# A change to a kernel

A Trainium2 kernel in Tile. Each change is traced through the code before it is run; then its result is given, and at the end why.

## The inputs

From the reference program:

~~~python
D_MODEL = 1024
BATCH = 1
SEQ = 512
DEPTH = 1
PLE_DIM = 256
ATTN_HEADS = 8
ATTN_KV_HEADS = 2
ATTN_HEAD_DIM = 64
ATTN_GROUPS = ATTN_HEADS // ATTN_KV_HEADS
WINDOW = 128
ATTN_BLOCK = 128
ROPE_THETA = 10000.0
DN_HEADS = 4
DN_HEAD_DIM = 128
DN_CONV = 4
DN_CHUNK = 64
D_FF = 4 * D_MODEL
EPS = 1e-6
ATTN_Q = ATTN_HEADS * ATTN_HEAD_DIM
ATTN_KV = ATTN_KV_HEADS * ATTN_HEAD_DIM
DN_W = DN_HEADS * DN_HEAD_DIM
MIX_WIDTH = ATTN_Q + DN_W
SPLIT_SIZES = (ATTN_Q, ATTN_KV, ATTN_KV, DN_W, DN_W, DN_W, DN_W, DN_HEADS, DN_HEADS)
D_IN = sum(SPLIT_SIZES)
CONV_CH = 3 * DN_W
RET_HEADS = 4
RET_DK = 128
RET_DV = 256
RET_CHUNK = 128
DIFF_HEADS = 4
DIFF_DK = 128
DIFF_DV = 256
Q_BLOCK = 128
N_GROUPS = 4
EXPERTS_PER_GROUP = 8
N_EXPERTS = 32
TOP_K = 2
D_EXPERT = 512
MOE_BLOCK = 128
RET_QK = 512
RET_V = 1024
DIFF_QK = 1024
DIFF_V = 1024
IN_OFFSETS = (512, 1024, 2048, 3072, 4096, 5120, 6144, 7168)
D_IN_2 = 8192
_drawn_inputs = setup_inputs
def setup_inputs(seed=0):
    out = dict(first_inputs(seed))
    for name, value in second_inputs(seed + 1).items():
        if name != "x":
            out[name + "_2"] = value
    return out
def setup_inputs(seed=0):
    import zlib
    import numpy as np
    out = dict(_drawn_inputs(seed))
    spreads = {}
    factors = {'sinks': 4.029,
     'norm_ple': 12.241,
     'lam_k2_2': 2.759,
     'diff_norm_2': 3.633,
     'b_router_expert_2': 3.697,
     'norm_final_2': 8.466,
     'b_router_group_2': 3.398}
    for name, (base, spread) in spreads.items():
        noise = np.random.default_rng([zlib.crc32(name.encode()), seed]).standard_normal(out[name].shape)
        drawn = base * np.exp(spread * noise) if base else spread * noise
        out[name] = __import__('jax').numpy.asarray(drawn.astype(out[name].dtype))
    for name, factor in factors.items():
        out[name] = (out[name] * factor).astype(out[name].dtype)
    return out
~~~

## The kernel

This version passes the check below. Parts that the changes do not touch are left out, as marked.

~~~python
from contextlib import ExitStack
import numpy as np
import concourse.bass as bass
import concourse.tile as tile
from concourse import mybir
from concourse._compat import with_exitstack
F32 = mybir.dt.float32
F32R = mybir.dt.float32r
I32 = mybir.dt.int32
AF = mybir.ActivationFunctionType
ALU = mybir.AluOpType
AX = mybir.AxisListType
PSUM = bass.MemoryType.PSUM
P = 128
S = 512
NT = S // P
D = 1024
KT = D // P
# ... lines 19 to 24 left out
_VECS = [("g_mix", 8), ("g_mlp", 8), ("g_ple", 8), ("g_fin", 8), ("g_mix2", 8), ("g_ffn2", 8),
         ("dn_norm", 1), ("diff_norm", 2), ("c", 8), ("conv", 48), ("lam", 4), ("sinks", 8),
         ("a_log", 16), ("dt_bias", 16), ("b_ada", 48), ("b_rt", 36)]
_VOFF = {}
_n = 0
for _k, _w in _VECS:
    _VOFF[_k] = (_n, _w)
    _n += _w
# ... lines 33 to 39 stand in the diff
def _offsets(spec):
    off, n = {}, 0
    for k, w in spec:
# ... lines 43 to 49 stand in the diff
    f32 = np.float32
    p = np.arange(P)[:, None]
    x = np.arange(P)[None, :]
    t = {}
    t["ident"] = (p == x).astype(f32)
    t["madd"] = np.where(p <= x, 0.0, NEG).astype(f32)
    lev = []
    for i in range(7):
        s = 1 << i
        lev.append(((x // (2 * s) == p // (2 * s)) & ((x // s) % 2 == 1) & ((p // s) % 2 == 0)).astype(f32))
    t["lev"] = np.concatenate(lev, 1)
# ... lines 61 to 66 left out
    t["cos1"] = np.cos(ang.astype(np.float64)).astype(f32)
    t["sin1"] = (np.sin(ang.astype(np.float64)) * sgn).astype(f32)
# ... lines 69 to 89 left out
    return {g: np.ascontiguousarray(np.concatenate([t[k].reshape(P, -1) for k, _ in spec], 1), f32)
            for g, spec in _GROUPS.items()}
# ... lines 92 to 99 left out
def _pack(I):
    A = {}
    I = {k: np.asarray(v) for k, v in I.items()}
    A["xT"] = np.ascontiguousarray(I["x"][0].T.reshape(KT, P, S).transpose(1, 0, 2)).reshape(P, -1)
    A["pT"] = np.ascontiguousarray(I["p"][0, 0].T.reshape(2, P, S).transpose(1, 0, 2)).reshape(P, -1)
    w = I["w_in"][0]
    aq, ak, av, dq, dk, dv, dz, db, da = np.split(w, np.cumsum([512, 128, 128, 512, 512, 512, 512, 4, 4])[:-1], axis=1)
    order = [0, 4, 1, 5, 2, 6, 3, 7]
    aq = aq.reshape(D, 8, 64)[:, order].reshape(D, 512)
    dba = np.concatenate([db, da, np.zeros((D, 120), w.dtype)], 1)
    A["w_in"] = _wt(np.concatenate([dba, av, dk, dq, dv, ak, aq, dz], 1))
    wo = I["w_o"][0]
    wo = np.concatenate([wo[:512].reshape(8, 64, D)[order].reshape(512, D), wo[512:]], 0)
    A["w_o"] = _wt(wo)
    A["w_up"] = _wt(I["w_up"][0])
    wd = I["w_down"][0]
    A["w_down"] = np.ascontiguousarray(
        wd.reshape(4, 8, P, 8, P).transpose(2, 0, 3, 1, 4)).reshape(P, -1)
    A["w_ple_gate"] = _wt(I["w_ple_gate"][0])
    A["w_ple_proj"] = _wt(I["w_ple_proj"][0])
    A["w_ada"] = np.ascontiguousarray(
        I["w_ada_2"][0].reshape(KT, P, 6, D).transpose(1, 2, 0, 3)).reshape(P, -1)
    w2 = I["w_in_2"][0]
    rq, rk, rv, rg, dq, dk, dv, gr, gd = np.split(w2, [512, 1024, 2048, 3072, 4096, 5120, 6144, 7168], axis=1)
    parts = []
    mv = lambda m: m.reshape(KT, P, 256).transpose(1, 0, 2).reshape(P, 2048)
    for h in range(4):
        c = slice(h * 256, (h + 1) * 256)
        parts += [_wt(dq[:, c]), _wt(dk[:, c]), mv(dv[:, c])]
    parts.append(_wt(gd))
    for h in range(4):
        b, c = slice(h * 128, (h + 1) * 128), slice(h * 256, (h + 1) * 256)
        parts += [_wt(rq[:, b]), _wt(rk[:, b]), mv(rv[:, c]), _wt(rg[:, c])]
    parts.append(_wt(gr))
    A["w_in2"] = np.ascontiguousarray(np.concatenate(parts, 1))
    A["w_diff_o"] = _wt(I["w_diff_o_2"][0])
    A["w_ret_o"] = _wt(I["w_ret_o_2"][0])
    A["w_out"] = _wt(I["w_out_2"][0])
    A["w_rt"] = np.ascontiguousarray(
# ... lines 139 to 144 left out
    A["w_exp"] = we
    v = {}
    v["g_mix"] = _col(I["norm_mix"][0])
# ... lines 148 to 152 left out
    v["dn_norm"] = _col(I["dn_norm"][0])
    v["diff_norm"] = _col(I["diff_norm_2"][0])
    v["c"] = _col(I["c_2"][0])
    v["conv"] = I["conv_w"][0].reshape(4, 12, P).transpose(2, 1, 0).reshape(P, 48)
    v["lam"] = np.stack([I["lam_q1_2"][0], I["lam_q2_2"][0], I["lam_k1_2"][0], I["lam_k2_2"][0]], 1)
    v["sinks"] = _bc(I["sinks"][0])
    v["a_log"] = _bc(np.tile(I["a_log"][0], 4))
    v["dt_bias"] = _bc(np.tile(I["dt_bias"][0], 4))
    v["b_ada"] = _col(I["b_ada_2"][0])
    v["b_rt"] = _bc(np.concatenate([I["b_router_group_2"][0], I["b_router_expert_2"][0]]))
    A["vecs"] = np.ascontiguousarray(np.concatenate([v[k].reshape(P, w_) for k, w_ in _VECS], 1))
    A["rows"] = np.ascontiguousarray(_bc(I["norm_final_2"]))
# ... lines 165 to 170 stand in the diff
        self.ctx, self.tc, self.nc, self.T = ctx, tc, tc.nc, T
        self.dbg = dbg or (lambda name, ap: None)
        self.cp = ctx.enter_context(tc.tile_pool(name="cp", bufs=1))
        self.ps = ctx.enter_context(tc.tile_pool(name="ps", bufs=4, space=PSUM))
        self.right = ctx.enter_context(ExitStack())
        self.wp = self.right.enter_context(self.pool("wp", "right"))
        self.hp = self.right.enter_context(self.pool("hp", "right"))
    def pool(self, name, side=None):
        return self.tc.tile_pool(name=name, bufs=1, side=side, reuse_waits="tile")
    def acc(self, name="acc"):
        return self.ps.tile([P, 512], F32, name=name, tag="acc", bufs=3)
    def pt(self, name="pt"):
        return self.ps.tile([P, 512], F32, name=name, tag="pt", bufs=5)
    def v(self, name, i=0, n=1):
        o = _VOFF[name][0]
        return self.vecs[:, o + i:o + i + n]
    def c(self, name, a=0, b=None):
# ... lines 188 to 195 stand in the diff
        if scale is None:
            nc.scalar.activation(hi, src, AF.Copy)
            nc.vector.tensor_sub(lo, src, hi.bitcast(F32))
        else:
            nc.scalar.activation(hi, src, AF.Identity, scale=scale)
# ... lines 201 to 207 stand in the diff
        self.split(hi, lo, raw)
        return hi, lo
    def wtile(self, name, i):
        return self.wchunk(self.T[name][:, i * 1024:(i + 1) * 1024])
    def mm3(self, ps, w, uh, ul, off=0, start=True, stop=True):
        nc = self.nc
        hi, lo = w
        n = len(uh)
        for k in range(n):
            ws = slice(off + k * P, off + (k + 1) * P)
            nc.tensor.matmul(ps, hi[:, ws], uh[k], start=(start and k == 0), stop=False)
            nc.tensor.matmul(ps, hi[:, ws], ul[k], start=False, stop=False)
            nc.tensor.matmul(ps, lo[:, ws], uh[k], start=False, stop=(stop and k == n - 1))
    def rsqrt(self, pool, src, m, scale, name):
        nc = self.nc
        ms = pool.tile([P, m], F32, name=name + "_ms", tag="rs_ms", bufs=2)
        r = pool.tile([P, m], F32, name=name + "_r", tag="rs_r", bufs=2)
        t = pool.tile([P, m], F32, name=name + "_t", tag="rs_t", bufs=2)
        o = pool.tile([P, m], F32, name=name, tag=name, bufs=1)
        nc.vector.tensor_scalar(ms, src, float(scale), EPS, op0=ALU.mult, op1=ALU.add)
        nc.scalar.activation(r, ms, AF.Ln)
        nc.scalar.activation(r, r, AF.Exp, scale=-0.5)
        nc.vector.tensor_mul(t, r, r)
        nc.vector.tensor_mul(t, t, ms)
        nc.vector.tensor_scalar(t, t, -0.5, 1.5, op0=ALU.mult, op1=ALU.add)
        nc.vector.tensor_mul(o, r, t)
        return o
    def rowsum(self, ps, acc):
        for j in range(NT):
            self.nc.tensor.matmul(ps[:, j:j + 1], acc[:, j * P:(j + 1) * P], self.ones[:, :1], start=True, stop=True)
    def rowbc(self, ps, col, n=NT):
        for j in range(n):
            self.nc.tensor.matmul(ps[:, j * P:(j + 1) * P], col[:, j:j + 1].to_broadcast([P, P]),
                                  self.c("ident"), start=True, stop=True)
    def transposes(self, ps, srcs, ident=None):
        for j, s in enumerate(srcs):
            self.nc.tensor.transpose(ps[:, j * P:(j + 1) * P], s, ident if ident is not None else self.c("ident"))
    def consts_in(self):
# ... lines 246 to 248 left out
        self.ct = {}
        self.load_consts(self.cp, "c0")
        self.ones = self.cp.tile([P, P], F32, name="ones")
        nc.gpsimd.memset(self.ones, 1.0)
    def u_tiles(self, n=KT):
        t = [[self.hp.tile([P, S], F32R, name=f"u{i}", tag="u", bufs=16) for i in range(n)] for _ in range(2)]
        return t
    def load_x(self):
        self.hT = [self.hp.tile([P, S], F32, name=f"hT{k}", tag="hT", bufs=KT) for k in range(KT)]
        for k in range(KT):
            self.nc.scalar.dma_start(self.hT[k], self.T["xT"][:, k * S:(k + 1) * S])
    def first(self):
        nc, tc, T = self.nc, self.tc, self.T
        self.load_x()
        self.mod = self.cp.tile([P, 48], F32, name="modT")
        self.w_rt = self.hp.tile([P, KT * 36], F32, name="w_rt")
        nc.scalar.dma_start(self.w_rt, T["w_rt"])
        self.mixer1()
        with ExitStack() as es:
            self.p2 = es.enter_context(self.pool("p2"))
            self.rope_tables()
            self.mlp()
# ... lines 271 to 279 stand in the diff
            self.split(uh[k], ul[k], self.hT[k], self.v(gname, k))
            sq = ss if k == 0 else tmp("sq")
            nc.scalar.activation(sq, self.hT[k], AF.Square)
            if k:
                nc.gpsimd.tensor_add(ss, ss, sq)
        ps = self.pt("ps_ss")
        self.rowsum(ps, ss)
        r = self.rsqrt(ap, ps[:, :NT], NT, 1.0 / D, "r_" + gname)
        pb = self.pt("ps_rb")
        self.rowbc(pb, r)
        rb = ap.tile([P, S], F32, name="rb")
        nc.scalar.activation(rb, pb, AF.Copy)
        return uh, ul, rb
    def mixer1(self):
# ... lines 294 to 303 stand in the diff
            gb = ap.tile([P, NT, 8], F32, name="gb")
            cosr, sinr = self.c("cos1"), self.c("sin1")
            nc.gpsimd.tensor_mul(cosr, cosr, rb)
            nc.gpsimd.tensor_mul(sinr, sinr, rb)
            def tile_(n):
                ps = self.acc()
                self.mm3(ps, self.wtile("w_in", n), uh, ul)
                return ps
            ps = tile_(0)
            t8 = tmp("t8")
            nc.vector.tensor_mul(t8[0:8, :], ps[0:8, :], rb[0:8, :])
# ... lines 315 to 318 left out
            G = self.gates(ap, gb)
            def conv(ps, ch, dst):
                xp = tmp("xp", S + 3)
                nc.gpsimd.memset(xp[:, 0:3], 0.0)
                nc.vector.tensor_mul(xp[:, 3:], ps, rb)
                y = tmp("cy")
                cw = lambda j: self.v("conv", ch * 4 + j)
                nc.scalar.activation(y, xp[:, 0:S], AF.Identity, scale=cw(0))
# ... lines 327 to 349 stand in the diff
                pv = self.pt("pv4")
                self.transposes(pv, [vT[:, c * P:(c + 1) * P] for c in range(NT)])
# ... lines 352 to 359 stand in the diff
            for i in range(5):
                ps = tile_(14 + i)
                rot = tmp("rot")
                for q in range(4):
                    s = q ^ 1
                    nc.scalar.activation(rot[q * 32:(q + 1) * 32, :], ps[s * 32:(s + 1) * 32, :], AF.Copy)
                o = big("aq")
                nc.vector.tensor_mul(o, ps, cosr)
# ... lines 368 to 388 stand in the diff
            for n in range(KT):
                ps = self.acc()
                self.mm3(ps, self.wtile("w_o", n), mh, ml)
                nc.vector.tensor_add(self.hT[n], self.hT[n], ps)
            for k in range(KT):
                self.dbg(f"h1_{k}", self.hT[k])
    def gates(self, ap, gb):
        nc = self.nc
        t = lambda n: ap.tile([P, NT, 4], F32, name=n)
        b_, a_ = gb[:, :, 0:4], gb[:, :, 4:8]
        v16 = lambda n: self.v(n, 0, 16).rearrange("p (c h) -> p c h", c=NT)
        beta = t("beta")
        nc.scalar.activation(beta, b_, AF.Exp, scale=-1.0)
        nc.vector.tensor_scalar_add(beta, beta, 1.0)
        nc.vector.reciprocal(beta, beta)
# ... lines 404 to 406 left out
        nc.scalar.activation(y, y, AF.Exp, scale=-1.0)
# ... lines 408 to 411 left out
        nc.vector.reciprocal(u, u)
        nc.vector.tensor_mul(d, d, u)
        nc.vector.tensor_add(y, y, d)
        nc.vector.scalar_tensor_tensor(y, x, 0.0, y, op0=ALU.max, op1=ALU.add)
        nc.scalar.activation(ea, v16("a_log"), AF.Exp)
        g = t("gg")
        nc.vector.scalar_tensor_tensor(g, y, -1.0, ea, op0=ALU.mult, op1=ALU.mult)
# ... lines 419 to 425 left out
        dl = ap.tile([P, 16], F32, name="dlast")
        nc.scalar.activation(dl, pl[:, 0:16], AF.Exp)
        kd = ap.tile([P, 16], F32, name="kdec")
        nc.vector.tensor_sub(kd, pl[:, 0:16], gc)
        nc.scalar.activation(kd, kd, AF.Exp)
        eg = ap.tile([P, 16], F32, name="egc")
        nc.scalar.activation(eg, gc, AF.Exp)
        bf = beta.rearrange("p c h -> p (c h)")
# ... lines 434 to 570 stand in the diff
        self.transposes(pv, [avT[:, c * P:(c + 1) * P] for c in range(NT)])
# ... lines 572 to 616 stand in the diff
            ap = es.enter_context(self.pool("mlp"))
            uh, ul, rb = self.norm_begin("g_mlp", ap)
            sc = ap.tile([P, KT], F32, name="silu_c")
            nc.scalar.activation(sc, self.v("c", 0, KT), AF.Silu)
            def ada(j):
                acc = ap.tile([P, D], F32, name="adac", bufs=2)
                for kk in range(KT // 2):
                    raw = ap.tile([P, 2 * D], F32, name="adaw", bufs=2)
                    o = (j * KT + 2 * kk) * D
                    nc.scalar.dma_start(raw, T["w_ada"][:, o:o + 2 * D])
                    for i in range(2):
                        k = 2 * kk + i
                        w = raw[:, i * D:(i + 1) * D]
                        if k == 0:
                            nc.vector.tensor_scalar_mul(acc, w, sc[:, 0:1])
                        else:
                            nc.vector.scalar_tensor_tensor(acc, w, sc[:, k:k + 1], acc, op0=ALU.mult, op1=ALU.add)
                pm = self.pt("pmod")
                for b in range(KT):
                    nc.tensor.matmul(pm[:, b:b + 1], acc[:, b * P:(b + 1) * P], self.ones[:, :1], start=True,
                                     stop=True)
                nc.vector.tensor_add(self.mod[:, j * KT:(j + 1) * KT], pm[:, 0:KT], self.v("b_ada", j * KT, KT))
            for c in range(4):
                ah, al = [], []
                for i in range(KT):
                    n = c * KT + i
                    ps = self.acc()
                    self.mm3(ps, self.wtile("w_up", n), uh, ul)
                    t = ap.tile([P, S], F32, name="relu", tag="tmp", bufs=6)
                    nc.vector.scalar_tensor_tensor(t, ps, 0.0, rb, op0=ALU.max, op1=ALU.mult)
                    nc.scalar.activation(t, t, AF.Square)
                    h = ap.tile([P, S], F32R, name="ah", tag="act", bufs=20)
                    l = ap.tile([P, S], F32R, name="al", tag="act", bufs=20)
                    self.split(h, l, t)
                    ah.append(h)
                    al.append(l)
# ... lines 653 to 655 left out
                for n in range(KT):
                    ps = self.acc()
                    self.mm3(ps, self.wtile("w_down", c * KT + n), ah, al)
                    nc.vector.tensor_add(self.hT[n], self.hT[n], ps)
            for k in range(KT):
                self.dbg(f"h2_{k}", self.hT[k])
            self.dbg("mod", self.mod)
    def ple(self):
        nc, tc, T = self.nc, self.tc, self.T
        with ExitStack() as es:
            ap = es.enter_context(self.pool("ple"))
            p = ap.tile([P, 2 * S], F32, name="pT")
            nc.scalar.dma_start(p, T["pT"])
            p2 = [ap.tile([P, 2 * S], F32R, name=f"p_{i}") for i in range(2)]
            self.split(p2[0], p2[1], p)
            ph, pl = [[t[:, k * S:(k + 1) * S] for k in range(2)] for t in p2]
            uh, ul, rb = self.norm_begin("g_ple", ap)
            tmp = lambda n: ap.tile([P, S], F32, name=n, tag="tmp", bufs=6)
            s1 = ap.tile([P, S], F32, name="s1")
            s2 = ap.tile([P, S], F32, name="s2")
            for n in range(KT):
                if n % 4 == 0:
                    wp = self.wtile("w_ple_proj", n // 4)
                pp = self.acc()
                self.mm3(pp, wp, ph, pl, off=(n % 4) * 2 * P)
                ps = self.acc()
                self.mm3(ps, self.wtile("w_ple_gate", n), uh, ul)
                g = tmp("gate")
                nc.vector.tensor_mul(g, ps, rb)
                nc.scalar.activation(g, g, AF.Sigmoid)
                nc.vector.tensor_mul(g, g, pp)
                nc.vector.tensor_add(self.hT[n], self.hT[n], g)
                for st, kw in ((s1, {}), (s2, dict(scale=self.v("g_fin", n)))):
                    q = st if n == 0 else tmp("sq")
                    nc.scalar.activation(q, self.hT[n], AF.Square, **kw)
                    if n:
                        nc.gpsimd.tensor_add(st, st, q)
                self.dbg(f"h3_{n}", self.hT[n])
            ps = self.pt("ps_s12")
            self.rowsum(ps, s1)
            self.rowsum(ps[:, NT:], s2)
            r1 = self.rsqrt(ap, ps[:, :NT], NT, 1.0 / D, "r_fin")
# ... lines 698 to 700 left out
            r2 = self.rsqrt(ap, m, NT, 1.0 / D, "r_mix2")
            nc.vector.tensor_mul(r2, r2, r1)
            rbs = []
            for r in (r1, r2):
                pb = self.pt("ps_rb")
                self.rowbc(pb, r)
                t = ap.tile([P, S], F32, name="rb12", bufs=2)
                nc.scalar.activation(t, pb, AF.Copy)
                rbs.append(t)
# ... lines 710 to 712 left out
            nc.vector.scalar_tensor_tensor(gm, sc1, 1.0, gm, op0=ALU.add, op1=ALU.mult)
            uh, ul = self.u_tiles()
            for k in range(KT):
                t = tmp("u2")
                nc.vector.scalar_tensor_tensor(t, self.hT[k], gm[:, k:k + 1], rbs[1], op0=ALU.mult, op1=ALU.mult)
                nc.scalar.activation(uh[k], t, AF.Identity, bias=sh1[:, k:k + 1])
                nc.vector.scalar_tensor_tensor(ul[k], t, sh1[:, k:k + 1], uh[k].bitcast(F32), op0=ALU.add,
                                               op1=ALU.subtract)
            for k in range(KT):
                nc.vector.scalar_tensor_tensor(self.hT[k], self.hT[k], self.v("g_fin", k), rbs[0], op0=ALU.mult,
                                               op1=ALU.mult)
            self.u2 = (uh, ul)
            for k in range(KT):
                self.dbg(f"x2_{k}", self.hT[k])
                self.dbg(f"u2h_{k}", uh[k])
                self.dbg(f"u2l_{k}", ul[k])
    def rope_tables(self):
        nc = self.nc
        self.load_consts(self.p2, "c3")
        self.cs = self.p2.tile([P, S], F32, name="cs2")
        self.sn = self.p2.tile([P, S], F32, name="sn2")
        with ExitStack() as es:
# ... lines 735 to 745 left out
            for _ in range(6):
                m, e = np.frexp(rest)
                part = float(np.ldexp(np.round(m * 256.0), int(e) - 8))
# ... lines 749 to 757 left out
    def mixer2(self):
        nc, tc, T = self.nc, self.tc, self.T
        uh, ul = self.u2
        H = 4
        scale = float(128.0 ** -0.5)
        with ExitStack() as es:
            ap = es.enter_context(self.pool("m2"))
            tmp = lambda n: ap.tile([P, S], F32, name=n, tag="tmp", bufs=6)
            big = lambda n: ap.tile([P, S], F32, name=n, tag="g", bufs=8)
            outs = lambda: [[ap.tile([P, S], F32R, name=f"o{i}", tag="o", bufs=16) for i in range(KT)]
                            for _ in range(2)]
            col = lambda n, m=4: ap.tile([P, m], F32, name=n, bufs=2)
            merged = [ap.tile([P, S], F32, name=f"mg{k}") for k in range(KT)]
            pos = [0]
            def tile_():
                ps = self.acc()
                self.mm3(ps, self.wtile("w_in2", pos[0]), uh, ul)
                pos[0] += 1
                return ps
# ... lines 777 to 803 left out
            def weighted(v, w, oh, ol, scales, mults):
                pn = self.pt("ps_hn")
                os_ = []
                for e in range(2):
                    po = self.pt("po")
# ... lines 809 to 811 left out
                    sq = tmp("sq")
# ... lines 813 to 824 left out
                pb = self.pt("ps_hb")
# ... lines 826 to 834 left out
            ls = ap.tile([P, 2], F32, name="lams")
# ... lines 836 to 847 left out
            for h in range(H):
# ... lines 849 to 851 left out
                aT = ap.tile([P, NT, S], F32, name="aT", tag="aT", bufs=2)
                for n in range(NT):
                    nk = (n + 1) * P
                    mx, se = col("dmx", 2), col("dse", 2)
# ... lines 856 to 862 left out
                    for c in range(2):
                        nc.scalar.activation(s[c][:, :nk], s[c][:, :nk], AF.Exp, bias=mx[:, c:c + 1], scale=scale,
                                             accum_out=se[:, c:c + 1])
# ... lines 866 to 870 left out
                    pp = self.pt("pdt")
# ... lines 872 to 952 left out
    def eload(self, src):
# ... lines 954 to 956 left out
        raw = pool.tile([P, 2048], F32, name="eraw", bufs=self.rawp.count(pool))
# ... lines 958 to 974 left out
    def norm_rows(self, ap):
# ... lines 976 to 978 left out
        for k in range(KT):
            sq = ss if k == 0 else sp("sq")
# ... lines 981 to 983 left out
        ps = self.pt("ps_ss")
        self.rowsum(ps, ss)
        r = self.rsqrt(ap, ps[:, :NT], NT, 1.0 / D, "r_ffn")
        pb = self.pt("ps_rb")
# ... lines 988 to 1005 left out
        for t in range(NT):
            for b in range(2):
                row = sp("h2row")
                pp = self.acc("ph2")
# ... lines 1010 to 1012 left out
    def rows_x1(self):
        nc = self.nc
        for t in range(NT):
            for b in range(2):
                pp = self.acc("px1")
                self.transposes(pp, [self.hT[4 * b + k][:, t * P:(t + 1) * P] for k in range(4)])
                nc.scalar.activation(self.x1[:, t, b * 512:(b + 1) * 512], pp, AF.Copy)
    def route(self, ap):
# ... lines 1021 to 1105 left out
        pb = self.pt("pslot")
# ... lines 1107 to 1123 left out
    def fetch(self, i, idx):
# ... lines 1125 to 1130 left out
        for b in range(2):
            px = self.pt("pxT")
# ... lines 1133 to 1144 left out
    def block(self, x, raw, ia, iw):
        nc, mo = self.nc, self.mo
        w = [self.econv(raw(c)) for c in range(6)]
        hs = []
# ... lines 1149 to 1155 left out
        pa = self.pt("paT")
# ... lines 1157 to 1160 left out
        for b in range(2):
# ... lines 1162 to 1164 left out
            dst = y[:, b * 512:(b + 1) * 512]
# ... lines 1166 to 1172 left out
    def experts(self):
        nc, tc, T = self.nc, self.tc, self.T
        def raw(e):
# ... lines 1176 to 1226 left out
def kernel_body(ctx, tc, T, out, dbg=None, stop=None):
# ... lines 1228 to 1242 left out
~~~

## The check

Each version is built for the chip and then run in the instruction-level simulator with its race detector on. The run must end, and the outputs must be finite and agree with the reference within bounds. A version can fail by a data race, a semaphore race, a deadlock, NaN or inf, wrong values, a read of memory that it has not written, or a refusal by the build. The simulator fills memory that was never written with NaN and refuses most reads of bytes that still belong to an earlier tile. Tile gives a tile its slot at its first write; tiles of one tag take their slots in the order in which the code first writes them, while other ready work may be reordered; a deadlock over slots is found when the kernel is built. The race detector takes semaphore waits and drains, with what follows from them, as order. Queue order serves between TensorE's matmuls and transposes, except in the row-tile case below; on another engine it does not order a compute instruction's write after an earlier compute instruction's read, whatever the distance. It also counts as data races, when nothing orders them, two engines on one PSUM bank and 32-partition quadrant, reads included; two matmuls from different row tiles of one tiling mode into one bank and quadrant; and two Pool instructions in which different Q7 cores both read or both write the same 16 partitions, the cores being counted from each operand's start partition. A wait on an engine's compute instruction covers its earlier compute instructions. Most reads of SBUF or PSUM bytes last written under another tensor's name are refused, padding included.

## Change 1, to the kernel above

~~~diff
--- before.py
+++ after.py
@@ -33,7 +33,8 @@
 NVEC = _n
 _CONSTS0 = [("ident", 128)]
 _CONSTS1 = [("madd", 128), ("lev", 7 * 128), ("utri", 128), ("sel_last", 128), ("mask_s", 256)]
-_CONSTSR = [("cos1", 512), ("sin1", 512)]
+_CONSTSR = [("cos1", 512)]
+_CONSTSS = [("sin1", 512)]
 _CONSTS3 = [("mask_d", 512), ("ret", 4 * 512), ("freq", 1), ("rsign", 1)]
 _CONSTS2 = [("iota_slot", S), ("iota_x", 96), ("iota_e", 32), ("strict", 128), ("iota_g", 4),
             ("tokval", 16)]
@@ -43,7 +44,7 @@
         off[k] = (n, w)
         n += w
     return off, n
-_GROUPS = {"c0": _CONSTS0, "c1": _CONSTS1, "cr": _CONSTSR, "c3": _CONSTS3, "c2": _CONSTS2}
+_GROUPS = {"c0": _CONSTS0, "c1": _CONSTS1, "cr": _CONSTSR, "cs": _CONSTSS, "c3": _CONSTS3, "c2": _CONSTS2}
 _COFF = {g: _offsets(spec) for g, spec in _GROUPS.items()}
 _CGRP = {k: g for g, spec in _GROUPS.items() for k, _ in spec}
 def _const_tables():
@@ -165,6 +166,19 @@
     A["pos"] = np.ascontiguousarray(_bc(I["positions_2"][0]))
     A.update(_const_tables())
     return A
+def _chain(*gens):
+    for g in gens:
+        yield from g
+def _zip(*gens):
+    gens = list(gens)
+    while gens:
+        for g in list(gens):
+            try:
+                next(g)
+            except StopIteration:
+                gens.remove(g)
+                continue
+            yield
 class K:
     def __init__(self, ctx, tc, T, out, dbg=None):
         self.out = out
@@ -188,8 +202,8 @@
         g = _CGRP[name]
         o, w = _COFF[g][0][name]
         return self.ct[g][:, o + a:o + (w if b is None else b)]
-    def load_consts(self, pool, g):
-        self.ct[g] = pool.tile([P, _COFF[g][1]], F32, name="ct_" + g)
+    def load_consts(self, pool, g, **kw):
+        self.ct[g] = pool.tile([P, _COFF[g][1]], F32, name="ct_" + g, **kw)
         self.nc.scalar.dma_start(self.ct[g], self.T[g])
     def split(self, hi, lo, src, scale=None):
         nc = self.nc
@@ -201,7 +215,7 @@
             nc.vector.scalar_tensor_tensor(lo, src, scale, hi.bitcast(F32), op0=ALU.mult, op1=ALU.subtract)
     def wchunk(self, ap):
         nc = self.nc
-        raw = self.wp.tile([P, 1024], F32, name="wraw", bufs=3)
+        raw = self.wp.tile([P, 1024], F32, name="wraw", bufs=2)
         hi = self.wp.tile([P, 1024], F32R, name="whi", bufs=3)
         lo = self.wp.tile([P, 1024], F32R, name="wlo", bufs=3)
         nc.sync.dma_start(raw, ap)
@@ -271,9 +285,9 @@
             self.ple()
             self.mixer2()
         self.moe()
-    def norm_begin(self, gname, ap):
-        nc = self.nc
-        tmp = lambda n: ap.tile([P, S], F32, name=n, tag="tmp", bufs=6)
+    def norm_begin(self, gname, ap, nb=6):
+        nc = self.nc
+        tmp = lambda n: ap.tile([P, S], F32, name=n, tag="tmp", bufs=nb)
         uh, ul = self.u_tiles()
         ss = tmp("ss")
         for k in range(KT):
@@ -294,10 +308,11 @@
         nc, tc, T = self.nc, self.tc, self.T
         with ExitStack() as es:
             ap = es.enter_context(self.pool("m1"))
-            tmp = lambda n, w=S: ap.tile([P, w], F32, name=n, tag="tmp", bufs=6)
+            tmp = lambda n, w=S: ap.tile([P, w], F32, name=n, tag="tmp", bufs=5)
             big = lambda n: ap.tile([P, S], F32, name=n, tag="g", bufs=10)
-            uh, ul, rb = self.norm_begin("g_mix", ap)
-            self.load_consts(ap, "cr")
+            uh, ul, rb = self.norm_begin("g_mix", ap, 5)
+            self.load_consts(ap, "cr", tag="g", bufs=10)
+            self.load_consts(ap, "cs", tag="g", bufs=10)
             self.load_consts(ap, "c1")
             qkv = {n: ap.tile([P, 4, S], F32, name=n) for n in ("kT", "qT")}
             vb = ap.tile([P, 4, NT, P], F32, name="vb")
@@ -327,23 +342,6 @@
                 for j in range(1, 4):
                     nc.vector.scalar_tensor_tensor(y, xp[:, j:j + S], cw(j), y, op0=ALU.mult, op1=ALU.add)
                 nc.scalar.activation(dst, y, AF.Silu)
-            for nm, n0, ch0 in (("kT", 2, 4), ("qT", 6, 0)):
-                t = qkv[nm]
-                pn = self.pt("ps_l2")
-                for h in range(4):
-                    conv(tile_(n0 + h), ch0 + h, t[:, h, :])
-                    sq = tmp("sq")
-                    nc.scalar.activation(sq, t[:, h, :], AF.Square)
-                    for j in range(NT):
-                        nc.tensor.matmul(pn[:, h * NT + j:h * NT + j + 1], sq[:, j * P:(j + 1) * P],
-                                         self.ones[:, :1], start=True, stop=True)
-                r = self.rsqrt(ap, pn[:, :16], 16, 1.0, "r_" + nm)
-                if nm == "qT":
-                    nc.vector.tensor_scalar_mul(r, r, float(128.0 ** -0.5))
-                for h in range(4):
-                    pb = self.pt("ps_l2b")
-                    self.rowbc(pb, r[:, h * NT:(h + 1) * NT])
-                    nc.vector.tensor_mul(t[:, h, :], t[:, h, :], pb)
             for h in range(4):
                 vT = tmp("vT")
                 conv(tile_(10 + h), 8 + h, vT)
@@ -352,8 +350,23 @@
                 beta = G["beta"].rearrange("p (c h) -> p h c", h=4)[:, h, :]
                 nc.vector.tensor_mul(vb[:, h], pv.rearrange("p (c d) -> p c d", c=NT),
                                      beta.unsqueeze(2).to_broadcast([P, NT, P]))
-            self.dbg("kT", qkv["kT"])
-            self.dbg("qT", qkv["qT"])
+            pn = self.pt("ps_l2")
+            for i, (nm, n0, ch0) in enumerate((("kT", 2, 4), ("qT", 6, 0))):
+                t = qkv[nm]
+                for h in range(4):
+                    conv(tile_(n0 + h), ch0 + h, t[:, h, :])
+                    sq = tmp("sq")
+                    nc.gpsimd.tensor_mul(sq, t[:, h, :], t[:, h, :])
+                    o = (4 * i + h) * NT
+                    self.rowsum(pn[:, o:], sq)
+            r = self.rsqrt(ap, pn[:, :32], 32, 1.0, "r_qk")
+            nc.vector.tensor_scalar_mul(r[:, 16:32], r[:, 16:32], float(128.0 ** -0.5))
+            for i, nm in enumerate(("kT", "qT")):
+                for h in range(4):
+                    pb = self.pt("ps_l2b")
+                    o = (4 * i + h) * NT
+                    self.rowbc(pb, r[:, o:o + NT])
+                    nc.vector.tensor_mul(qkv[nm][:, h, :], qkv[nm][:, h, :], pb)
             avT = big("avT")
             nc.vector.tensor_mul(avT, tile_(1), rb)
             aq = []
@@ -368,21 +381,33 @@
                 nc.gpsimd.tensor_mul(rot, rot, sinr)
                 nc.vector.tensor_add(o, o, rot)
                 aq.append(o)
-            oT = self.delta(ap, qkv["kT"], qkv["qT"], vb, G, big)
             mh, ml = self.u_tiles(4)
-            self.sliding(ap, aq[0], aq[1:], avT, mh, ml)
+            oT = [big("oT") for _ in range(4)]
             z = []
-            for i in range(4):
-                t = tmp("zt")
-                nc.vector.tensor_mul(t, tile_(19 + i), rb)
-                o = big("z")
-                nc.scalar.activation(o, t, AF.Silu)
-                nc.gpsimd.tensor_scalar_mul(o, o, self.v("dn_norm"))
-                z.append(o)
+            slide = self.sliding(ap, aq[0], aq[1:], avT, mh, ml, tmp)
+            work = self.delta(ap, qkv["kT"], qkv["qT"], vb, G, oT)
+            def gate():
+                for i in range(4):
+                    o = big("z")
+                    ps = self.acc()
+                    w = self.wtile("w_in", 19 + i)
+                    for part in range(4):
+                        self.mm3(ps, w, uh[2 * part:2 * part + 2], ul[2 * part:2 * part + 2], off=2 * part * P,
+                                 start=(part == 0), stop=(part == 3))
+                        if part < 3:
+                            yield
+                    nc.vector.tensor_mul(o, ps, rb)
+                    z.append(o)
+                    yield
+            fill = _chain(slide, gate())
+            for _ in work:
+                next(fill, None)
+            for _ in fill:
+                pass
             dh, dl = self.u_tiles(4)
             self.delta_out(ap, oT, z, dh, dl, tmp)
+            self.load_x()
             mh, ml = mh + dh, ml + dl
-            self.load_x()
             for k in range(KT):
                 self.dbg(f"mh{k}", mh[k])
                 self.dbg(f"ml{k}", ml[k])
@@ -434,137 +459,147 @@
         be = ap.tile([P, 16], F32, name="begc")
         nc.vector.tensor_mul(be, bf, eg)
         return dict(beta=bf, gc=gc, dl=dl, kd=kd, be=be)
-    def delta(self, ap, kT, qT, vb, G, big):
+    def delta(self, ap, kT, qT, vb, G, oT):
         nc = self.nc
         H = 4
         r4 = lambda t: t.rearrange("p (h c) -> p h c", h=H)
         bch = lambda cols: cols.unsqueeze(2).to_broadcast([P, H, P])
-        S_ = None
-        oT = [big("oT") for _ in range(H)]
         ident4 = self.c("ident").unsqueeze(1).to_broadcast([P, H, P])
-        for c in range(NT):
+        lv = lambda i: self.c("lev", i * P, (i + 1) * P).unsqueeze(1).to_broadcast([P, H, P])
+        w = lambda n, b: ap.tile([P, H, P], F32, name=n, bufs=b)
+        y = lambda n: self.hp.tile([P, H, P], F32, name=n, tag="hT", bufs=KT)
+        x = lambda n: ap.tile([P, H, P], F32, name=n, tag="dw", bufs=5)
+        done = {}
+        def each(ps, f):
+            for h in range(H):
+                a, b = f(h)
+                nc.tensor.matmul(ps[:, h * P:(h + 1) * P], a, b, start=True, stop=True)
+        def prep(c):
             sl = slice(c * P, (c + 1) * P)
-            w = lambda n, b=2: ap.tile([P, H, P], F32, name=n, bufs=b)
-            y = lambda n: self.hp.tile([P, H, P], F32, name=n, tag="hT", bufs=KT)
-            x = lambda n: ap.tile([P, H, P], F32, name=n, tag="dw", bufs=6)
             col = lambda n: G[n][:, c * 4:(c + 1) * 4]
             pg = self.pt("pg4")
             self.rowbc(pg, col("gc"), 4)
             eg = x("eg")
             nc.scalar.activation(eg, r4(pg), AF.Exp)
+            qg = y("qg")
+            nc.gpsimd.tensor_mul(qg, qT[:, :, sl], eg)
             dt = x("dt")
             for h in range(H):
                 nc.vector.scalar_tensor_tensor(dt[:, h, :], pg[:, h * P:(h + 1) * P], col("gc")[:, h:h + 1],
                                                self.c("madd"), op0=ALU.subtract, op1=ALU.add)
             nc.scalar.activation(dt, dt, AF.Exp)
+            yield
+            pq = self.pt("pq4")
+            each(pq, lambda h: (kT[:, h, sl], qT[:, h, sl]))
+            aT = y("aT")
+            nc.vector.tensor_mul(aT, r4(pq), dt)
             pb = self.pt("pb4")
             self.rowbc(pb, col("beta"), 4)
-            db = x("db")
-            nc.vector.tensor_mul(db, r4(pb), dt)
+            nc.vector.tensor_mul(dt, r4(pb), dt)
+            yield
             pk = self.pt("pk4")
-            pq = self.pt("pq4")
-            for h in range(H):
-                hs = slice(h * P, (h + 1) * P)
-                nc.tensor.matmul(pk[:, hs], kT[:, h, sl], kT[:, h, sl], start=True, stop=True)
-                nc.tensor.matmul(pq[:, hs], kT[:, h, sl], qT[:, h, sl], start=True, stop=True)
-            lt = y("lt")
-            nc.vector.tensor_mul(lt, r4(pk), db)
-            aT = y("aT")
-            nc.vector.tensor_mul(aT, r4(pq), dt)
-            qg = y("qg")
-            nc.gpsimd.tensor_mul(qg, qT[:, :, sl], eg)
+            each(pk, lambda h: (kT[:, h, sl], kT[:, h, sl]))
+            lt = w("lt", 2)
+            nc.vector.tensor_mul(lt, r4(pk), dt)
+            yield
             pk2 = self.pt("pkt4")
             self.transposes(pk2, [kT[:, h, sl] for h in range(H)])
-            kb, kd = y("kb"), w("kd")
+            kb, kd = w("kb", 2), w("kd", 3)
             nc.vector.tensor_mul(kb, r4(pk2), bch(col("be")))
             nc.vector.tensor_mul(kd, r4(pk2), bch(col("kd")))
-            lv = lambda i: self.c("lev", i * P, (i + 1) * P).unsqueeze(1).to_broadcast([P, H, P])
-            U = w("U", 4)
+            U = w("U", 3)
             l1 = x("ls")
-            nc.gpsimd.tensor_mul(l1, lt, lv(0))
+            nc.vector.tensor_mul(l1, lt, lv(0))
             nc.vector.tensor_sub(U, ident4, l1)
+            yield
             pT = self.pt("pT4")
             self.transposes(pT, [U[:, h, :] for h in range(H)])
-            Tm = w("Tm", 4)
+            Tm = w("Tm", 3)
             nc.scalar.activation(Tm, r4(pT), AF.Copy)
             for i in range(1, 7):
                 ls = x("ls")
                 nc.gpsimd.tensor_mul(ls, lt, lv(i))
+                yield
                 pa = self.pt("pa4")
-                for h in range(H):
-                    nc.tensor.matmul(pa[:, h * P:(h + 1) * P], ls[:, h, :], Tm[:, h, :], start=True, stop=True)
+                each(pa, lambda h: (ls[:, h, :], Tm[:, h, :]))
                 A = x("A")
                 nc.scalar.activation(A, r4(pa), AF.Copy)
-                p2 = self.pt("pu4")
-                for h in range(H):
-                    nc.tensor.matmul(p2[:, h * P:(h + 1) * P], A[:, h, :], U[:, h, :], start=True, stop=True)
+                yield
                 if i < 6:
                     p1 = self.pt("pt4")
-                    for h in range(H):
-                        nc.tensor.matmul(p1[:, h * P:(h + 1) * P], U[:, h, :], A[:, h, :], start=True, stop=True)
-                    T2 = w("Tm", 4)
+                    each(p1, lambda h: (U[:, h, :], A[:, h, :]))
+                    T2 = w("Tm", 3)
                     nc.vector.tensor_sub(T2, Tm, r4(p1))
                     Tm = T2
-                U2 = w("U", 4)
+                p2 = self.pt("pu4")
+                each(p2, lambda h: (A[:, h, :], U[:, h, :]))
+                U2 = w("U", 3)
                 nc.vector.tensor_sub(U2, U, r4(p2))
                 U = U2
+            yield
             pu = self.pt("pu")
-            pw = self.pt("pw")
-            for h in range(H):
-                hs = slice(h * P, (h + 1) * P)
-                nc.tensor.matmul(pu[:, hs], U[:, h, :], vb[:, h, c, :], start=True, stop=True)
+            each(pu, lambda h: (U[:, h, :], vb[:, h, c, :]))
+            us = w("uw", 4)
+            nc.scalar.activation(us, r4(pu), AF.Copy)
+            wT = None
+            if c:
+                pw = self.pt("pw")
+                each(pw, lambda h: (kb[:, h, :], U[:, h, :]))
+                wT = w("uw", 4)
+                nc.scalar.activation(wT, r4(pw), AF.Copy)
+            done[c] = (us, wT, qg, aT, kd)
+            yield
+        state = [None]
+        def scan(c):
+            sl = slice(c * P, (c + 1) * P)
+            us, wT, qg, aT, kd = done.pop(c)
+            S0 = state[0]
+            vn = us
+            if c:
+                px = self.pt("px")
+                each(px, lambda h: (wT[:, h, :], S0[:, h, :]))
+                nc.vector.tensor_sub(vn, us, r4(px))
+            yield
+            if c < NT - 1:
+                psn = self.pt("psn")
+                each(psn, lambda h: (kd[:, h, :], vn[:, h, :]))
+                S1 = w("St", 2)
                 if c:
-                    nc.tensor.matmul(pw[:, hs], kb[:, h, :], U[:, h, :], start=True, stop=True)
-            vn = x("vn")
-            if c:
-                us, wT = x("us"), x("wT")
-                nc.scalar.activation(us, r4(pu), AF.Copy)
-                nc.scalar.activation(wT, r4(pw), AF.Copy)
-                px = self.pt("px")
-                for h in range(H):
-                    nc.tensor.matmul(px[:, h * P:(h + 1) * P], wT[:, h, :], S_[:, h, :], start=True, stop=True)
-                nc.vector.tensor_sub(vn, us, r4(px))
-            else:
-                nc.scalar.activation(vn, r4(pu), AF.Copy)
+                    for h in range(H):
+                        nc.vector.scalar_tensor_tensor(S1[:, h, :], S0[:, h, :], G["dl"][:, c * 4 + h:c * 4 + h + 1],
+                                                       psn[:, h * P:(h + 1) * P], op0=ALU.mult, op1=ALU.add)
+                else:
+                    nc.vector.tensor_copy(S1, r4(psn))
+                state[0] = S1
             po = self.pt("po")
             for h in range(H):
                 hs = slice(h * P, (h + 1) * P)
                 if c:
-                    nc.tensor.matmul(po[:, hs], S_[:, h, :], qg[:, h, :], start=True, stop=False)
+                    nc.tensor.matmul(po[:, hs], S0[:, h, :], qg[:, h, :], start=True, stop=False)
                 nc.tensor.matmul(po[:, hs], vn[:, h, :], aT[:, h, :], start=(c == 0), stop=True)
             for h in range(H):
                 nc.scalar.activation(oT[h][:, sl], po[:, h * P:(h + 1) * P], AF.Copy)
-            if c < NT - 1:
-                psn = self.pt("psn")
-                for h in range(H):
-                    nc.tensor.matmul(psn[:, h * P:(h + 1) * P], kd[:, h, :], vn[:, h, :], start=True, stop=True)
-                S2 = w("St", 2)
-                if c:
-                    for h in range(H):
-                        nc.vector.scalar_tensor_tensor(S2[:, h, :], S_[:, h, :], col("dl")[:, h:h + 1],
-                                                       psn[:, h * P:(h + 1) * P], op0=ALU.mult, op1=ALU.add)
-                else:
-                    nc.vector.tensor_copy(S2, r4(psn))
-                S_ = S2
-        return oT
+            yield
+        yield from _zip(prep(0), prep(1))
+        yield from _zip(prep(2), prep(3), _chain(scan(0), scan(1)))
+        yield from _chain(scan(2), scan(3))
     def delta_out(self, ap, oT, z, dh, dl, tmp):
         nc = self.nc
         H = 4
         pn = self.pt("ps_on")
         for h in range(H):
             sq = tmp("sq")
-            nc.scalar.activation(sq, oT[h], AF.Square)
-            for j in range(NT):
-                nc.tensor.matmul(pn[:, h * NT + j:h * NT + j + 1], sq[:, j * P:(j + 1) * P], self.ones[:, :1],
-                                 start=True, stop=True)
+            nc.gpsimd.tensor_mul(sq, oT[h], oT[h])
+            self.rowsum(pn[:, h * NT:], sq)
         r = self.rsqrt(ap, pn[:, :16], 16, 1.0 / P, "r_o")
         for h in range(H):
-            nc.gpsimd.tensor_mul(z[h], oT[h], z[h])
+            nc.scalar.activation(z[h], z[h], AF.Silu)
+            nc.vector.scalar_tensor_tensor(z[h], z[h], self.v("dn_norm"), oT[h], op0=ALU.mult, op1=ALU.mult)
             pb = self.pt("ps_ob")
             self.rowbc(pb, r[:, h * NT:(h + 1) * NT])
             nc.vector.tensor_mul(z[h], z[h], pb)
             self.split(dh[h], dl[h], z[h])
-    def sliding(self, ap, akT, aqT, avT, dh, dl):
+    def sliding(self, ap, akT, aqT, avT, dh, dl, tmp):
         nc = self.nc
         sc = 0.125
         pv = self.pt("pav")
@@ -572,45 +607,53 @@
         v = ap.tile([P, NT, P], F32, name="av")
         nc.scalar.activation(v, pv.rearrange("p (c d) -> p c d", c=NT), AF.Copy)
         col = lambda n: ap.tile([P, 4], F32, name=n, bufs=2)
-        for n in range(NT):
+        def unit(n, g):
             k0 = max(n - 1, 0) * P
             nk = (n + 1) * P - k0
             mask = self.c("mask_s", 256 - nk)
-            po = self.pt("pao")
-            for g in range(2):
-                rr = slice(g * 64, g * 64 + 64)
-                sinks = self.v("sinks", 4 * g, 4)
-                mx, se, sd = col("amx"), col("ase"), col("asd")
-                s = ap.tile([P, 4, 256], F32, name="as", bufs=2)
-                for i in range(4):
-                    ps = self.pt("pas")
-                    nc.tensor.matmul(ps[:, :nk], aqT[i][rr, n * P:(n + 1) * P], akT[rr, k0:k0 + nk], start=True,
-                                     stop=True)
-                    nc.vector.tensor_tensor_reduce(s[:, i, :nk], ps[:, :nk], mask, 1.0, -3e38, op0=ALU.add,
-                                                   op1=ALU.max, accum_out=mx[:, i:i + 1])
-                nc.vector.scalar_tensor_tensor(mx, mx, sc, sinks, op0=ALU.mult, op1=ALU.max)
-                nc.vector.tensor_sub(sd, sinks, mx)
-                nc.vector.tensor_scalar_mul(mx, mx, -1.0)
-                nc.scalar.activation(sd, sd, AF.Exp)
-                for i in range(4):
-                    nc.scalar.activation(s[:, i, :nk], s[:, i, :nk], AF.Exp, bias=mx[:, i:i + 1], scale=sc,
-                                         accum_out=se[:, i:i + 1])
-                nc.vector.tensor_add(se, se, sd)
-                nc.vector.reciprocal(se, se)
-                for i in range(4):
-                    nc.vector.tensor_scalar_mul(s[:, i, :nk], s[:, i, :nk], se[:, i:i + 1])
-                for kt in range(nk // P):
-                    pp = self.pt("pap")
-                    self.transposes(pp, [s[:, i, kt * P:(kt + 1) * P] for i in range(4)])
-                    pT = ap.tile([P, 512], F32, name="apT", tag="tmp", bufs=6)
-                    nc.scalar.activation(pT, pp, AF.Copy)
-                    nc.tensor.matmul(po[g * 64:(g + 1) * 64, :], v[:, k0 // P + kt, g * 64:(g + 1) * 64], pT,
-                                     start=(kt == 0), stop=(kt == nk // P - 1))
+            rr = slice(g * 64, g * 64 + 64)
+            sinks = self.v("sinks", 4 * g, 4)
+            mx, se, sd = col("amx"), col("ase"), col("asd")
+            s = ap.tile([P, 4, 256], F32, name="as", bufs=2)
+            for i in range(4):
+                ps = self.pt("pas")
+                nc.tensor.matmul(ps[:, :nk], aqT[i][rr, n * P:(n + 1) * P], akT[rr, k0:k0 + nk], start=True,
+                                 stop=True)
+                nc.vector.tensor_tensor_reduce(s[:, i, :nk], ps[:, :nk], mask, 1.0, -3e38, op0=ALU.add,
+                                               op1=ALU.max, accum_out=mx[:, i:i + 1])
+                if i % 2:
+                    yield
+            nc.vector.scalar_tensor_tensor(mx, mx, sc, sinks, op0=ALU.mult, op1=ALU.max)
+            nc.vector.tensor_sub(sd, sinks, mx)
+            nc.vector.tensor_scalar_mul(mx, mx, -1.0)
+            nc.scalar.activation(sd, sd, AF.Exp)
+            for i in range(4):
+                nc.scalar.activation(s[:, i, :nk], s[:, i, :nk], AF.Exp, bias=mx[:, i:i + 1], scale=sc,
+                                     accum_out=se[:, i:i + 1])
+            yield
+            nc.vector.tensor_add(se, se, sd)
+            nc.vector.reciprocal(se, se)
+            for i in range(4):
+                nc.vector.tensor_scalar_mul(s[:, i, :nk], s[:, i, :nk], se[:, i:i + 1])
+            yield
+            pTs = []
+            for kt in range(nk // P):
+                pp = self.pt("pap")
+                self.transposes(pp, [s[:, i, kt * P:(kt + 1) * P] for i in range(4)])
+                pT = tmp("apT")
+                nc.scalar.activation(pT, pp, AF.Copy)
+                pTs.append(pT)
+            yield
+            po = self.pt("pao")[rr, :]
+            for kt, pT in enumerate(pTs):
+                nc.tensor.matmul(po, v[:, k0 // P + kt, rr], pT, start=(kt == 0), stop=(kt == len(pTs) - 1))
             for i in range(4):
                 src = po[:, i * P:(i + 1) * P]
-                dst = dh[i][:, n * P:(n + 1) * P]
+                dst = dh[i][rr, n * P:(n + 1) * P]
                 nc.scalar.activation(dst, src, AF.Copy)
-                nc.vector.tensor_sub(dl[i][:, n * P:(n + 1) * P], src, dst.bitcast(F32))
+                nc.vector.tensor_sub(dl[i][rr, n * P:(n + 1) * P], src, dst.bitcast(F32))
+            yield
+        return _chain(*[_zip(unit(n, 0), unit(n, 1)) for n in range(NT)])
     def mlp(self):
         nc, tc, T = self.nc, self.tc, self.T
         with ExitStack() as es:
~~~

### Trace

1. The hunks in order.
 - Constants: `cr` is split into `cr` (cos1, 512) and `cs` (sin1, 512).
 - `_chain` and `_zip` are added as generator helpers.
 - `load_consts` takes tag arguments, and `wraw` goes from 3 to 2 buffers.
 - `norm_begin` takes `nb`; mixer1's `tmp` goes from 6 to 5 buffers.
 - cos1 and sin1 now live in tag "g" (10 buffers).
 - The k/q block moves after the v block, with one `ps_l2` bank, 32 columns and a Pool square.
 - mixer1's tail: `mh, ml` and `oT` are made early; `slide`, `work` and `gate` are interleaved; `load_x` moves up.
 - `delta`: `prep`/`scan` generators, new tags `lt`, `kb`, `uw`, with `kd`, `U`, `Tm` and `dw` resized.
 - `delta_out`: Pool square, Silu here, fused multiply.
 - `sliding`: generator `unit(n, g)`, one `pao` bank for each (n, g) in place of one for each n.

2. Constants. `c("sin1")` resolves through `_CGRP` to "cs" and `self.ct["cs"]`, loaded before `cosr, sinr` are taken. `_const_tables` builds one array for each entry of `_GROUPS`. The declaration of inputs is left out, so whether it follows `_GROUPS` cannot be read.

3. k/q block. `pn` is written at columns o = 0, 4, ..., 28, four columns each, so 32 columns, and `rsqrt` reads `pn[:, :32]`. The scale of q falls on columns 16 to 31. Every matmul has `start=True`; this clears bits, not data, and no group stays open across columns. `conv` uses no pt bank, so holding one bank blocks nothing. The Pool square reads SBUF only, which is legal. This closes.

4. SBUF. Delta tiles of 2 KiB in tags of `ap`: before, kd 2, U 4, Tm 4, St 2, dw 6 = 18. After, lt 2, kb 2, kd 3, U 3, Tm 3, uw 4, St 2, dw 5 = 24, so +12 KiB. Savings: the `cr` tile 4 KiB, `wraw` 4 KiB, one `tmp` slot about 2 KiB. Net growth is about 2 KiB. Visible mixer1 tiles: wp 32, u 32, hT 16, w_rt 1.1, g 20, tmp about 10, c1 6, kT/qT 16, vb 8, delta 48, av 2, as 8, cp about 2.2, that is about 201 KiB plus small columns, against about 208 KiB usable by the Trainium skill's SBUF page. Some tiles are left out, but nothing printed exceeds the space.

5. Generators, counted. `unit` yields 6 times (i = 1, i = 3, exps, normalise, transposes, end), so each n takes 12 fill steps and all of `slide` takes 48. `gate` adds 16. `prep` yields 4 + 12 + 2 = 18 times, so the first `_zip` takes 36 work steps. `scan` yields twice. `done.pop(0)` comes after both first preps finish, and the third `_zip` argument runs `scan(0)` first. Python order is sound.

6. Tag "g". The first-write order is cr, cs, avT, aq0 to aq4 (8), then oT0 to oT3 in `scan(0)`, then z0 to z3. `scan(0)` reaches its `oT` copies in round 2 of the second phase, work step 42. The multiply into z0 is at fill step 52. oT takes two unused slots and those of cr and cs, whose last readers are the aq loop. z0 follows the oT tiles in first-write order. No fault by itself.

7. Tag "u" has `bufs=16`. `uh, ul` from `norm_begin` take all 16. `mh, ml = self.u_tiles(4)` needs 8 more, first written in `unit`: `mh` by `nc.scalar.activation(dst, src, AF.Copy)`, `ml` by the `nc.vector.tensor_sub` after it. When does a slot come free? `gate` still reads `uh[2 * part:...]` and `ul` for i = 0 to 3, so even uh[0] is held until the matmuls of part 0 of i = 3. Hence the first copy out of any `pao` waits for z3's matmuls, which stand later in the code. Reordering may still bring those forward.

8. Does the old order survive the same wait? There `po = self.pt("pao")` was made once for each n, so at most 4 of 5 pt banks waited, and the fifth served `pas` and `pap` in turn. All sliding scores could finish, `zt` and z could be written, acc slots came free, and z3 ran. The old count resolves, with one bank to spare.

9. Now the new count. `po = self.pt("pao")[rr, :]` is one bank for each (n, g), 8 in all. Each `po` is read only by the copy into `dst` and the subtraction that depends on it, so each stays held until u slots come free. They are first written at fill steps 11, 12, 23, 24, 35, 36, 47, 48. After step 24 four are held, and the delta banks share the fifth one after another; each of them is evacuated into `ap` or hT-tag tiles and needs no second live bank. At step 35, the unit (2, 0), the fifth `pao` takes the last of `bufs=5`. No pt tile later in first-write order can get a slot.

10. Can z3's matmuls run without any later pt tile? They write `ps = self.acc()`, tag "acc" with `bufs=3`. z0, z1 and z2 take the three, so z3 needs z0's bank, freed by `nc.vector.tensor_mul(o, ps, rb)`. That writes z0 of tag "g", whose first write comes after oT0 to oT3 (step 6). Those are written from `po = self.pt("po")` in `scan(0)`, near step 42, a pt tile later than the fifth `pao` of step 35. So it has no bank.

11. The cycle: `pao` of (2, 0) and the four before wait for `dst` slots in "u". Those wait for the last reader of `uh`, z3's matmuls. These wait for z0's acc bank, z0's multiply waits for its turn in "g" behind oT, and oT waits for `scan(0)`'s pt bank, which waits for a `pao` bank. Could other ready work break it? An earlier evacuation of any `pao` needs a "u" slot, and all 16 have pending readers in z3. The weights do not help either: `whi` and `wlo` rotate freely with 3 buffers and cannot supply the missing acc bank. Nothing breaks the cycle.

12. Remaining places. `delta_out` reads z after Silu in place, with the dn_norm column as scalar: legal. `pao` rows by g put the two groups in separate banks, and `dh[i][rr]` covers both halves of the partitions before `w_o` reads them. hT: qg and aT for four chunks fill 8 slots, all last read in `scan(3)`, before `load_x` writes. `vn = us` is updated in place elementwise. These close.

13. Weighing. The slot cycle is certain on every schedule that keeps first-write order within tags, and it is met while slots are assigned, before any run. The space total is close but not shown to overflow. The forecast is a deadlock over slots, found at the build.

Verdict before the run: it deadlocks (chance of passing: 6 in 100).

### Result

The version deadlocked.

~~~text
DeadlockException: Deadlock detected!
Tile u0_1112 (needed by I-1328, InstActivation from kernel.py::653) is waiting for a slot of tag 'u' of pool 'hp' (bufs=16); all of that tag's slots are held by u0_103, u0_95, u1_104, u1_96, u2_105, u2_97, u3_106, u3_98, u4_107, u4_99, u5_100, u5_108, u6_101, u6_109, u7_102, u7_110.
Tile acc_2329 (needed by I-2336, InstMatmult from kernel.py::232) is waiting for a slot of tag 'acc' (without tag= or offset=, a tile's tag is its name) of pool 'ps' (bufs=3); all of that tag's slots are held by acc_2099, acc_2171, acc_2250.
Tile whi_2739 (needed by I-2742, InstActivation from kernel.py::211) is waiting for a slot of tag 'whi' (without tag= or offset=, a tile's tag is its name) of pool 'wp' (bufs=3); all of that tag's slots are held by whi_2331, whi_2675, whi_2707.
Tile wraw_2802 (needed by I-2805, InstDMACopy from kernel.py::221) is waiting for a slot of tag 'wraw' (without tag= or offset=, a tile's tag is its name) of pool 'wp' (bufs=2); all of that tag's slots are held by wraw_2738, wraw_2770.
Tile pu_1813 (needed by I-1814, InstMatmult from kernel.py::476) is waiting for a slot of tag 'pt' of pool 'ps' (bufs=5); all of that tag's slots are held by pao_1326, pao_1343, pao_1572, pao_1590, pao_1802.
If the tiles on a line above must be live at the same time, raise bufs= for their tag or give some of them another tag.
  line 1282, in kernel: with tile.TileContext(nc) as tc:
~~~

## Trying a fix

Steps 7 to 11 already found this fault. u0_1112 is the first `mh` tile, waiting for readers of `uh` that end with z3. acc_2329 is z3's bank, and pu_1813 stands behind five `pao` tiles. A repair can let `gate` finish without any blocked `pao`.

~~~diff
--- before.py
+++ after.py
@@ -400,5 +400,5 @@
                     z.append(o)
                     yield
-            fill = _chain(slide, gate())
+            fill = _chain(gate(), slide)
             for _ in work:
                 next(fill, None)
~~~

`gate` now ends at fill step 16, and the first copy out of a `pao` comes at step 27, so "u" has free slots. In "g", z0 to z3 take two unused slots and those of cr and cs; oT0 takes avT's. oT1 to oT3 wait for the last sliding scores, about fill step 56. Meanwhile only the `po` banks of `scan(0)` and `scan(1)` are held, leaving three of five for `prep` and `slide`. The remaining risks are this wait and the tight SBUF total. Chance of passing: 83 in 100.

The patched version passed the check.

The build found an order over the slots and the check passed; the patched version was not run on a chip. The patch cures the fault for the check and keeps every interleaved generator. What it gives up: `gate` no longer stands beside the later `prep` steps, and oT1 to oT3 now wait for the last sliding scores. The run does not confirm the forecast's step counts or held banks one by one.

## Why change 1 failed

A PSUM bank whose copy out waits for such a slot stays held as well.

The kernel before also first wrote `mh, ml` ahead of the gate's last read of `uh` in the code, but it held one `pao` for each n, at most 4 of 5 banks, so one bank stayed free for the rest.

On a chip. The build stops while the instructions are being ordered, so no program exists and nothing reaches a chip.

The trace in hindsight. The forecast was right and so was the cause; steps 7, 9 and 10 decided it. Step 10 placed the block at `scan(0)`'s `po`, near step 42; that tile is indeed blocked, but the message names the earlier pu_1813, at work step 36.
False: step 11, "`whi` and `wlo` rotate freely with 3 buffers": whi_2331, 2675 and 2707 hold all three and whi_2739 waits, though outside the cycle.
False: step 12, "all last read in `scan(3)`": chunk c's aT is last read in `scan(c)`, and qg of chunk 0 is not read there.
False: step 4, "about 201 KiB plus small columns": `rb`, 2 KiB, was missed, so about 203 KiB.
Step 2 rested on left-out lines; the patched version passed with "cs" in use, so that input was there. The pass shows no second fault behind the deadlock.

To carry over. When an output tile's first write stands in the code ahead of the last reader of a full tag, count the PSUM banks that must wait for that reader, and check that one stays free for the work the reader itself depends on.
